# A change to a kernel

A Trainium2 kernel in raw Bass. Each change is traced through the code before it is run; then its result is given, and at the end why.

## The inputs

From the reference program:

~~~python
D_MODEL = 1024
BATCH = 1
SEQ = 128
DEPTH = 1
DEC_BATCH = 1
DEC_SEQ = 512
PAST_LEN = 128
GRID_W = 64
H_ATT = 8
HEAD_DIM = 64
D_ATT = H_ATT * HEAD_DIM
D_HYENA = 512
D_MIX = D_ATT + D_HYENA
D_IN = 3 * D_ATT + 3 * D_HYENA
NA_ROWS = 8
NA_COLS = 16
Q_BLOCK = 128
SHORT_CONV = 3
FILTER_BANDS = 16
EMB_DIM = 1 + 2 * FILTER_BANDS
FILTER_FF = 64
DECAY_TARGET = 1e-2
FAST_DECAY_PCT = 0.3
SLOW_DECAY_PCT = 1.5
MIN_DECAY = math.log(DECAY_TARGET) / SLOW_DECAY_PCT
MAX_DECAY = math.log(DECAY_TARGET) / FAST_DECAY_PCT
N_GROUPS = 4
EXPERTS_PER_GROUP = 4
N_EXPERTS = N_GROUPS * EXPERTS_PER_GROUP
TOP_K = 2
D_EXPERT = 512
N_MOD = 6
EPS = 1e-6
NEG_INF = -1e30
kernel_name = "hybrid_na_hyena_hmoe_diffusion_step"
f32 = jnp.float32
~~~

The reference program's inputs, by name, type and shape:

~~~text
x_prompt: float32 [1, 128, 1024]
x_sample: float32 [1, 512, 1024]
cache_k: float32 [1, 1, 128, 8, 64]
cache_v: float32 [1, 1, 128, 8, 64]
c: float32 [1, 1024]
c_ctx: float32 [1024]
w_ada: float32 [1, 1024, 6144]
b_ada: float32 [1, 6144]
norm1_g: float32 [1, 1024]
w_in: float32 [1, 1024, 3072]
rpb: float32 [1, 8, 15, 31]
conv_w: float32 [1, 3, 1536]
conv_b: float32 [1, 1536]
filt_w1: float32 [1, 33, 64]
filt_b1: float32 [1, 64]
filt_w2: float32 [1, 64, 64]
filt_b2: float32 [1, 64]
filt_w3: float32 [1, 64, 1024]
filt_freq: float32 [1, 64]
hyena_skip: float32 [1, 512]
gnorm_att: float32 [1, 512]
gnorm_hyena: float32 [1, 512]
w_out: float32 [1, 1024, 1024]
norm2_g: float32 [1, 1024]
router_grp_w: float32 [1, 1024, 4]
router_grp_b: float32 [1, 4]
router_exp_w: float32 [1, 1024, 16]
router_exp_b: float32 [1, 16]
w_gate: float32 [1, 16, 1024, 512]
w_up: float32 [1, 16, 1024, 512]
w_down: float32 [1, 16, 512, 1024]
final_g: float32 [1024]
~~~

## The kernel

This version passes the check below. Parts that the changes do not touch are left out, as marked.

~~~python
import math
from contextlib import ExitStack
import numpy as np
import concourse.bass as bass
from concourse import mybir
F32 = mybir.dt.float32
F16 = mybir.dt.float16
F32R = mybir.dt.float32r
I32 = mybir.dt.int32
U32 = mybir.dt.uint32
ALU = mybir.AluOpType
ACT = mybir.ActivationFunctionType
AX = mybir.AxisListType.X
P = 128
D = 1024
KT = D // P
LAT, CTX = 512, 128
TOK = LAT + CTX
NT = TOK // P
CT = NT - 1
H, DH = 8, 64
# ... lines 22 to 27 left out
NE = NG * EPG
# ... lines 29 to 36 left out
CAP = 128
# ... lines 38 to 45 left out
def psum_jobs():
    jobs = []
    turn = [0]
    def add(name, eng, bank=None):
        if bank is None:
            bank = turn[0] % 6
# ... lines 52 to 155 left out
def program(nc, a, outs):
    ctx = ExitStack()
    with ctx:
        def sb(name, shape, dt=F32):
            return ctx.enter_context(nc.sbuf_tensor(name, shape, dt))
        def sem(name):
            return ctx.enter_context(nc.semaphore(name))
        bank = [ctx.enter_context(nc.psum_tensor(f"bank{i}", [P, 512], F32)) for i in range(8)]
# ... lines 164 to 172 left out
        hT = part("hT", 84, [P, KT, TOK], F32)
        hTh, hTl = part("hTh", 64, [P, KT, TOK]), part("hTl", 84, [P, KT, TOK])
        WP = [[part(f"WP{c}{r}", kb, [P, QW]) for r, kb in enumerate(kbs)] for c, kbs in enumerate(WIN_KB)]
        WH = part("WH", 128, [P, HALVES, 4, QW])
        slot_kb = [0, 16, 32, 48, 164, 180]
        slot = [part(f"slot{i}", kb, [P, 4 * QW], F32)[:, :] for i, kb in enumerate(slot_kb)]
        WL = [part(f"WL{i}", kb, [P, 4, QW]) for i, kb in enumerate(slot_kb)]
        big = sb("big", [P, 198 * KB])
        def at(kb, *shape):
            n = int(np.prod(shape))
            v = big[:, int(kb * KB):int(kb * KB) + n]
            if len(shape) == 1:
                return v
            names = "abcd"[:len(shape)]
            return v.rearrange(f"p ({' '.join(names)}) -> p {' '.join(names)}",
                               **{x: s for x, s in zip(names[1:], shape[1:])})
        x = at(64, NT, D)
        s_flt, d_flt = at(104, NT, CH), at(114, NT, CH)
        dec = at(124, NT, CH)
        zf = at(134, TOK)
        mw3 = at(136.5, 2 * CH)
        mh = [at(140.5, TOK), at(143, TOK)]
        KR, KI = at(147, NT, CH), at(157, NT, CH)
        mtmp = [at(167, TOK), at(169.5, TOK)]
        fbuf = at(172, 2, CH)
        xn = at(178, NT, D)
# ... lines 199 to 206 left out
        hyoT = at(104, CB, TOK)
        sq = at(178, CB, TOK)
        t1 = at(140, 2, TOK)
        QT, KTt = at(114.25, CB, TOK), at(124.5, CB, TOK)
# ... lines 211 to 220 left out
        attT = at(186, CB, TOK)
        gt1 = at(84, 2, D)
        G2 = at(92, 2, D)
        SH2 = [at(180, D), at(100, D)]
        wtmp = at(122.25, 2, 2, 512)
        h2 = at(130.5, 2, D)
        h2T = at(138.5, 2, KT, P)
        xg = at(84, 2, D)
        hid = at(104, FE)
        sil = at(106, FE)
# ... lines 231 to 237 stand in the diff
        mrow = [at(151, 2, 512)[0:2], at(108, 2, 512)[0:2]]
        g2row = at(112, 512)[0:2]
        ckT = sb("ckT", [P, CB, P])
        craw = at(176, CH)
        cv = at(196, CH)
        cond = sb("cond", [P, KT, 2])
        scond = sb("scond", [P, KT, 2])
        csig = sb("csig", [P, KT, 2])
        mcol = sb("mcol", [P, 2, KT, 2])
        g1c = sb("g1c", [P, KT])
        cwb = sb("cwb", [P, 3, CB, 4])
        chn = sb("chn", [P, 3, CB])
        mlp_c = sb("mlp_c", [FF, 3])
        mlp_f = sb("mlp_f", [FF, 2])
        w12 = sb("w12", [FF, 2, FF])
        bmask = sb("bmask", [P, NT])
        maskb = sb("maskb", [P, 3, 3 * NA_COLS])
        dftp = sb("dftp", [P, 4, P])
# ... lines 256 to 262 stand in the diff
        rmx = sb("rmx", [P, 4])
        nmx = sb("nmx", [P, 4])
        rsum = sb("rsum", [P, 4])
        rinv = sb("rinv", [P, 4])
# ... lines 267 to 282 stand in the diff
        drained = {"act": sem("act_bank_drained"), "dve": sem("dve_bank_drained")}
        chunk_in = [sem(f"chunk_in{i}") for i in range(NRING)]
        in_mlp, in_dec, in_cond, in_small, in_x, in_base, in_ctx = (
            sem(n) for n in ("in_mlp", "in_dec", "in_cond", "in_small", "in_x", "in_base", "in_ctx"))
# ... lines 287 to 289 left out
        gt1_in, g2_in, sh2_in, tail_in = sem("gt1_in"), sem("g2_in"), sem("sh2_in"), sem("tail_in")
# ... lines 291 to 311 left out
        epsb = sb("epsb", [P, 1])
# ... lines 313 to 316 left out
        gather_go = sem("gather_go")
        sel_ok, idx_full, idx_ok = sem("sel_ok"), sem("idx_full"), sem("idx_ok")
# ... lines 319 to 321 left out
        used = [sem(f"weight_used_{w}") for w in ("gate", "up", "down")]
        xgT_full, xh_ok, xl_ok = sem("xgT_full"), sem("xgT_high_ok"), sem("xgT_low_ok")
        sil_ok, hid_ok = sem("silu_ok"), sem("hid_ok")
# ... lines 325 to 331 stand in the diff
        strip_ok = sem("strip_ok")
        y_cpA, y_cpD = sem("y_copied_act"), sem("y_copied_dve")
        f_cmb, f_rt, f_ok, f_out = sem("f_cmb"), sem("f_rt"), sem("f_ok"), sem("f_out")
        def full(eng, *name):
            eng.wait_ge(pe_full, JOB[name] + 1)
            return bank[JOBS[JOB[name]][1]]
# ... lines 338 to 341 left out
        def wait_past(eng, sema, count):
            if not isinstance(count, int) or count > 0:
                eng.wait_ge(sema, count)
        def win_high(act, c, r):
            i = PROJ[c][1]
            act.wait_ge(chunk_in[i % NRING], 16 * (i // NRING + 1))
            act.copy(WP[c][r][:, :], slot[i % NRING][:, r * QW:(r + 1) * QW]).then_inc(wp_high, 1)
# ... lines 349 to 353 left out
        def expert_steps(eng, p, step):
            for m in range(3):
                step(p, m // 2, m % 2, m)
            with eng.Fori(1, pairs - 2) as i:
                step(p, i, 1)
                step(p, i + 1, 0)
            for m in range(NE - 3, NE + 1):
                step(p, m // 2, m % 2, m)
# ... lines 362 to 370 left out
        def turned_h2(act, b):
            for g in range(2):
# ... lines 373 to 375 left out
                drain(act.copy(h2T[:, b % 2, 4 * g:4 * g + 4, :].rearrange("p a b -> p (a b)"), bk[:, :]), "h2T", b, g)
# ... lines 377 to 385 left out
        pairs = NE // 2
        block = ctx.enter_context(nc.Block())
        @block.sync
        def _(sp):
            sp.dma_start(zf[0:EMB, :], a["zf"]).then_inc(in_mlp, 16)
            sp.dma_start(w12[0:EMB, 0, :], a["w1"]).then_inc(in_mlp, 16)
            sp.dma_start(w12[:, 1, :], a["w2"]).then_inc(in_mlp, 16)
            sp.dma_start(mlp_c[:, :], a["mlp_c"]).then_inc(in_mlp, 16)
            sp.dma_start(mw3[0:FF, :], a["w3"]).then_inc(in_mlp, 16)
            def load_chunk(i):
                if i >= NRING:
                    full(sp, *LAST_JOB[i - NRING])
# ... lines 398 to 400 left out
                sp.dma_start(chunk_view(i), src).then_inc(chunk_in[i % NRING], 16)
            load_chunk(0)
            sp.dma_start(dec, a["dec"].rearrange("(t p) n -> p t n", p=P)).then_inc(in_dec, 16)
            sp.dma_start(bmask[:, :], a["bmask"]).then_inc(in_dec, 16)
            load_chunk(1)
            sp.dma_start(x, a["x"].rearrange("(t p) n -> p t n", p=P)).then_inc(in_x, 16)
            load_chunk(2)
            sp.dma_start(dftp[:, :, :], a["dftp"]).then_inc(in_dft, 16)
            for i in range(3, NCH):
                load_chunk(i)
            full(sp, "V", NT - 1)
            sp.dma_start(x, a["x"].rearrange("(t p) n -> p t n", p=P)).then_inc(in_x, 16)
            wg, wu, wd = a["w_gate"], a["w_up"], a["w_down"]
            def load_expert(e, s, ended=None):
                for j, w in enumerate((wg, wu, wd)):
                    if ended is not None:
                        sp.wait_ge(used[j], ended * 4)
                    src = w[bass.ds(e, 1), :, :] if not isinstance(e, int) else w[e:e + 1, :, :]
                    n = 512 if j < 2 else 1024
                    src = src.rearrange("a (k p) n -> p (a k) n", p=P)
                    sp.dma_start(slot[3 * s + j].rearrange("p (k n) -> p k n", n=n), src)\
                      .then_inc(ew_in[3 * s + j], 16)
            full(sp, *LAST_JOB[-1])
            load_expert(0, 0)
            sp.wait_ge(h2_ok, NT)
            load_expert(1, 1)
            with sp.Fori(1, pairs) as i:
                for s in range(2):
                    load_expert(i * 2 + s, s, i * 2 + (s - 1))
            sp.wait_ge(route_ok, 1)
            v = sp.value_load(over[0:1, 0:1])
            with sp.If(v > 0):
                with sp.Fori(1, NT) as t:
# ... lines 434 to 439 stand in the diff
            sp.wait_ge(f_out, 16 * NT)
            sp.wait_ge(kv_out, 32)
        @block.gpsimd
        def _(pool):
            n_chain = [0]
            def link(ins):
                n_chain[0] += 1
                ins.then_inc(pool_chain, 1)
                pool.wait_ge(pool_chain, n_chain[0])
# ... lines 449 to 452 left out
            link(pool.affine_select(out=tri[:, :], in_=ones[:, :], compare_op=ALU.is_gt, fill=0.0,
                                    base=0, pattern=[[1, P]], channel_multiplier=-1))
            pool.memset(over[:, :], 0).then_inc(consts_ok, 1)
# ... lines 456 to 462 stand in the diff
            for r in range(ROWS):
                pool.dma_start(base[r * NA_COLS:(r + 1) * NA_COLS].rearrange("p h r c -> p h (r c)"),
                               a["rpb"][:, :, (NA_ROWS - 1 - r) * 3 * NA_COLS:(2 * NA_ROWS - 1 - r) * 3 * NA_COLS])\
                    .then_inc(in_base, 16)
            link(pool.memset(Tm, 0.0))
            pool.wait_ge(in_small, 5 * 16)
            pool.wait_ge(in_base, 16 * ROWS)
            def load_modulations():
# ... lines 471 to 474 left out
                for c in range(2):
                    for dst, v, s_in in ((gt1[:, c, :], 2, gt1_in), (G2[:, c, :], 4, g2_in), (SH2[c], 3, sh2_in)):
                        pool.dma_start(dst, m_dram[c:c + 1, v * D:(v + 1) * D].rearrange("a n -> (a n)")
                                       .partition_broadcast(P)).then_inc(s_in, 16)
            for u in range(CT * H):
# ... lines 480 to 483 left out
                kind = 0 if b == 0 else 2 if b == CT - 1 else 1
                for j, t in enumerate(kts):
# ... lines 486 to 488 left out
                    in1 = maskb[:, kind, dt * NA_COLS:(dt + 1) * NA_COLS].unsqueeze(1)\
                        .broadcast_to([P, NA_ROWS, NA_COLS])
# ... lines 491 to 499 left out
            for b in range(NT):
                for n in range(2):
# ... lines 502 to 504 left out
                    link(pool.tensor_tensor(w, w, gt1[:, b // CT, n * 512:(n + 1) * 512], ALU.mult))
# ... lines 506 to 510 left out
            pool.wait_ge(h2_out[0], 16 * 3)
            pool.wait_ge(h2_out[1], 16 * 2)
            def gather(n, s):
                pool.wait_ge(idx_ok, n + 1)
# ... lines 515 to 522 stand in the diff
                                   .partition_broadcast(P)).then_inc(tail_in, 16)
                pool.dma_start(fg, a["fg"].partition_broadcast(P)).then_inc(tail_in, 16)
            def one_pass(p, then=None):
                for s in range(2):
# ... lines 527 to 556 stand in the diff
            def link(ins):
                n_chain[0] += 1
                ins.then_inc(act_chain, 1)
                act.wait_ge(act_chain, n_chain[0])
# ... lines 561 to 572 left out
            for layer in range(2):
                act.wait_ge(sin_arg, layer + 1)
                act.activation(mh[layer][0:FF, :], mtmp[0][0:FF, :], ACT.Sin).then_inc(sin_ok, 1)
                if layer == 0:
                    b = full(act, "ckT")
                    drain(act.copy(ckT[:, :, :].rearrange("p a b -> p (a b)"), b[:, :]), "ckT")
# ... lines 579 to 581 left out
            for t in range(NT):
                link(act.activation(xn[:, t, :], x[:, t, :], ACT.Square, scale=1.0 / 32.0,
                                    accum_out=ss[:, 0, t:t + 1]))
            act.wait_ge(consts_ok, 2)
            act.activation(ss[:, 1, :], ss[:, 0, :], ACT.Sqrt, bias=epsb[:, :]).then_inc(x_rt, 1)
            for kt in range(NT):
                for ri, K in enumerate((KR, KI)):
                    b = full(act, "kf", kt, ri)
                    drain(act.copy(K[:, kt, :], b[:, :]), "kf", kt, ri)
                if kt == 0:
                    act.wait_ge(x_rs, 1)
                act.activation(xn[:, kt, :], x[:, kt, :], ACT.Copy, scale=ss[:, 2, kt:kt + 1]).then_inc(xn_ok, 1)
# ... lines 594 to 596 left out
            for k in range(KT):
                have(act, "xT", k)
                act.copy(hTh[:, k, 0:LAT], hT[:, k, 0:LAT]).then_inc(hTh_ok, 1)
# ... lines 600 to 602 left out
            act.copy(hTh[:, :, LAT:TOK], hT[:, :, LAT:TOK]).then_inc(hTh_ok, 1)
            for c in range(3):
                for cb in range(CB):
# ... lines 606 to 611 left out
                    drain(act.copy(dst, b[:, :].rearrange("p (b r c) -> p b r c", r=ROWS, c=NA_COLS)), "hy", c, cb)
# ... lines 613 to 617 left out
                drain(act.copy(ustrip[:, :, LAT + 2:LAT + 2 + CTX],
                               b[:, :].rearrange("p (a n) -> p a n", n=CTX)), "hyp", c)
                have(act, "hyp", c)
                for cb in range(CB):
# ... lines 622 to 624 left out
                    act.activation(dst, ustrip[:, cb, 1:UW - 2], ACT.Identity, scale=cwb[:, HYROW[c], cb, 1:2],
                                   bias=cwb[:, HYROW[c], cb, 3:4]).then_inc(tap_ok, 1)
            for t in range(NT):
                b = full(act, "zT", t)
                drain(act.copy(zt[:, t, :], b[:, :]), "zT", t)
# ... lines 630 to 652 left out
            for cb in range(CB):
                act.activation(hyoT[:, cb, :], hyoT[:, cb, :], ACT.Copy, scale=chn[:, 1, cb:cb + 1]).then_inc(hg_ok, 1)
            have(act, "invp")
            act.dma_start(cv, a["cv"]).then_inc(in_ctx, 16)
            for ch, dst, scale in (("q", QT, DH ** -0.5), ("k", KTt, 1.0)):
                for cb in range(CB):
                    b = full(act, ch, cb)
                    drain(act.activation(dst[:, cb, 0:LAT], b[:, :], ACT.Copy, scale=scale), ch, cb)
# ... lines 661 to 666 left out
                drain(act.activation(dst[:, :, LAT:TOK], b[:, :].rearrange("p (a n) -> p a n", n=CTX), ACT.Copy,
                                     scale=scale), ch + "p")
            for t in range(NT):
                b = full(act, "V", t)
                drain(act.copy(V[:, t, :], b[:, :]), "V", t)
            b = full(act, "nk")
            drain(act.copy(nkb, b[:, :]), "nk")
            have(act, "nk")
            act.dma_start(outs["v"], V[:, CT, :]).then_inc(kv_out, 16)
# ... lines 676 to 684 left out
            def probs_turned(u):
# ... lines 686 to 689 left out
                drain(act.copy(PT[:, u % 2, 0:nk, :].rearrange("p a b -> p (a b)"), b[:, 0:nk * P]), "pt", u)
# ... lines 691 to 701 left out
            act.activation(ss[:, 6, :], ss[:, 5, :], ACT.Sqrt, scale=1.0 / CH, bias=epsb[:, :]).then_inc(att_rt, 1)
            att_squares(NT - 1)
            have(act, "ast", NT - 1)
            act.activation(ss[:, 4, :], ss[:, 3, :], ACT.Sqrt, scale=1.0 / CH, bias=epsb[:, :]).then_inc(att_rt, 1)
            for b in range(NT + 2):
                if b > 1:
                    turned_h2(act, b - 2)
                if b < NT:
                    act.wait_ge(wt2_ok, 2 * b + 2)
                    link(act.activation(sqd, x[:, b, :], ACT.Square, scale=1.0 / 32.0, accum_out=ss[:, 0, b:b + 1]))
                    act.activation(ss[:, 1, b:b + 1], ss[:, 0, b:b + 1], ACT.Sqrt, bias=epsb[:, :]).then_inc(n_rt, 1)
            act.wait_ge(route_e, 1)
            act.activation(R[:, 1, :, 0:NG], R[:, 0, :, 0:NG], ACT.Exp).then_inc(route_a, 1)
            act.wait_ge(route_e, 2)
            act.activation(R[:, 9, :, 0:1], R[:, 8, :, 0:1], ACT.Exp).then_inc(route_a, 1)
            def high_parts(w, n, s, freed, count):
                act.wait_ge(ew_in[3 * s + w], (n - s) * 8 + 16)
                for r in range(4):
                    if freed is not None:
                        wait_past(act, freed, count + (r + 1))
                    act.copy(WH[:, high_half(w, s), r, :], quarter(s, w, r)).then_inc(high_ok[w], 1)
            def rows_high(n):
                for g in range(2):
                    act.wait_ge(xgT_full, n * 2 + (g + 1))
                    act.copy(xgTh[:, 4 * g:4 * g + 4, :].rearrange("p a b -> p (a b)"), bank[g][:, :]).then_inc(xh_ok, 1)
            def step(p, i, s, m=None):
                n = (i + p * pairs) * 2 + s
                if m == 0:
                    high_parts(1, n, s, None, 0)
                elif m == 1:
                    high_parts(1, n, s, used[0], (n - 1) * 4)
                elif m != NE:
                    high_parts(1, n, s, used[2], (n - 2) * 4)
                if m != NE:
                    act.wait_ge(used[0], n * 4 + 4)
                    wait_past(act, hid_ok, n)
                    act.activation(sil, bank[2][:, :], ACT.Silu).then_inc(sil_ok, 1)
                if m != 0:
                    act.wait_ge(hidT_full, n)
                    act.copy(hidTh[:, :, :].rearrange("p a b -> p (a b)"), bank[4][:, :]).then_inc(hh_ok, 1)
                    if m == NE:
                        high_parts(2, n - 1, 1 - s, used[1], (n - 1) * 4)
                    else:
                        high_parts(2, n - 1, 1 - s, used[0], n * 4)
                if m is None or m + 1 < NE:
                    rows_high(n + 1)
                    high_parts(0, n + 1, 1 - s, used[1], n * 4)
                if m != 0:
# ... lines 750 to 758 stand in the diff
            def one_pass(p):
                wait_past(act, used[2], p * (NE * 4))
                high_parts(0, p * NE, 0, None, 0)
# ... lines 762 to 779 stand in the diff
                    link(act.activation(sqd, x[:, q, :], ACT.Square, scale=1.0 / 32.0, accum_out=ss[:, 0, q:q + 1]))
                    act.activation(ss[:, 1, q:q + 1], ss[:, 0, q:q + 1], ACT.Sqrt, bias=epsb[:, :]).then_inc(f_rt, 1)
        @block.vector
        def _(dve):
            n_chain = [0]
            def link(ins):
                n_chain[0] += 1
                ins.then_inc(dve_chain, 1)
                dve.wait_ge(dve_chain, n_chain[0])
# ... lines 789 to 805 left out
            for layer in range(2):
# ... lines 807 to 809 left out
                for i, (lo, hi) in enumerate(((0, LAT), (LAT, TOK))):
# ... lines 811 to 837 left out
            drain(dve.scalar_tensor_tensor(out=mcol[:, 0], in0=mc[:, 1], scalar=1.0,
                                           in1=g1c[:, :].unsqueeze(2).broadcast_to([P, KT, 2]),
# ... lines 840 to 842 left out
            dve.reciprocal(ss[:, 2, :], ss[:, 1, :]).then_inc(x_rs, 1)
# ... lines 844 to 846 left out
            def input_low(k):
                dve.wait_ge(hTh_ok, k + 1)
                part = (slice(None), k, slice(0, LAT)) if k < KT else (slice(None), slice(None), slice(LAT, TOK))
# ... lines 850 to 931 left out
            drain(dve.tensor_copy(ss[:, 5, :], b[:, 0:NT]), "hst")
            have(dve, "hst")
            dve.tensor_copy(rsh[:, 1, :], ss[:, 5, :]).then_inc(hrt, 1)
            for r in range(4):
                win_low(dve, 5, r)
            def scores(u):
# ... lines 938 to 943 left out
                else:
                    dve.wait_ge(tm_ok, CT * H)
# ... lines 946 to 973 left out
            def stat(b):
                bk = full(dve, "ast", b)
                drain(dve.tensor_copy(ss[:, 3, b:b + 1], bk[:, b:b + 1]), "ast", b)
# ... lines 977 to 990 left out
            link(dve.reciprocal(rsh[:, 1, :], ss[:, 6, :]))
            dve.wait_ge(att_rt, 2)
            link(dve.reciprocal(rsh[:, 0, :], ss[:, 4, :]))
            def modulated(b):
                c = b // CT
                dve.wait_ge(n_rt, b + 1)
                link(dve.reciprocal(ss[:, 2, b:b + 1], ss[:, 1, b:b + 1]))
# ... lines 998 to 1000 left out
                link(dve.scalar_tensor_tensor(out=h2[:, b % 2, :], in0=x[:, b, :], scalar=ss[:, 2, b:b + 1],
# ... lines 1002 to 1006 left out
            dve.wait_ge(in_small, 80)
# ... lines 1008 to 1029 left out
            def r4(i):
                return R[:, i, :, 0:NG]
            def r1(i):
                return R[:, i, :, 0:1]
            def over4(v):
                return v.broadcast_to([P, NT, NG])
            def first_max(val, mx, out, tmp, low):
                link(dve.tensor_reduce(mx, val, AX, ALU.max))
                link(dve.tensor_tensor(out, val, over4(mx), ALU.is_equal))
                link(dve.scalar_tensor_tensor(out=tmp, in0=out, scalar=-float(NG),
                                              in1=iota[:, 0:NG].unsqueeze(1).broadcast_to([P, NT, NG]),
                                              op0=ALU.mult, op1=ALU.add))
                link(dve.tensor_reduce(low, tmp, AX, ALU.min))
# ... lines 1043 to 1047 left out
            prod = R[:, 10].rearrange("p t (g j) -> p t g j", j=EPG)
            link(dve.tensor_tensor(prod, el, r4(3).unsqueeze(3).broadcast_to([P, NT, NG, EPG]), ALU.mult))
            link(dve.tensor_reduce(r4(6), prod.rearrange("p t g j -> p t j g"), AX, ALU.add))
# ... lines 1051 to 1053 left out
            dve.tensor_tensor(r1(8), r1(12), r1(2), ALU.subtract).then_inc(route_e, 1)
            A1, A2, A = R[:, 13], R[:, 14], R[:, 15]
            for dst, j1 in ((A1, 7), (A2, 11)):
                link(dve.tensor_tensor(dst.rearrange("p t (g j) -> p t g j", j=EPG),
# ... lines 1058 to 1063 stand in the diff
            have(dve, "rank")
            link(dve.scalar_tensor_tensor(out=rankm[:, :, :], in0=rk, scalar=1.0, in1=A, op0=ALU.add, op1=ALU.mult))
# ... lines 1066 to 1077 stand in the diff
                    part = slice(4 * g, 4 * g + 4)
                    dve.tensor_tensor(xgTl[:, part, :].rearrange("p a b -> p (a b)"), bank[g][:, :],
                                      xgTh[:, part, :].rearrange("p a b -> p (a b)").bitcast(F32), ALU.subtract)\
                       .then_inc(xl_ok, 1)
# ... lines 1082 to 1086 left out
            def step(p, i, s, m=None):
                n = (i + p * pairs) * 2 + s
                more = m is None or m + 2 < NE
                if more:
                    slots_of(n + 2, i * 2 + (s + 2), s)
                if m != NE:
                    low_parts(1, n, s)
                if m != 0:
                    dve.wait_ge(hh_ok, n)
                    dve.tensor_tensor(hidTl[:, :, :].rearrange("p a b -> p (a b)"), bank[4][:, :],
                                      hidTh[:, :, :].rearrange("p a b -> p (a b)").bitcast(F32), ALU.subtract)\
                       .then_inc(hl_ok, 1)
                    low_parts(2, n - 1, 1 - s)
                if m != NE:
                    dve.wait_ge(used[1], n * 4 + 4)
# ... lines 1102 to 1108 stand in the diff
                    low_parts(0, n + 1, 1 - s)
                if m != 0:
                    dve.wait_ge(used[2], n * 4)
                    wait_past(dve, y_out[1 - s], (n - 1 - (1 - s)) * 8)
                    dve.tensor_copy(yout[:, 1 - s, 512:1024], bank[6][:, :]).then_inc(y_cpD, 1)
            def rest_of_routing():
                dve.wait_ge(route_a, 2)
                link(dve.tensor_reduce(r1(5), r4(1), AX, ALU.add))
                link(dve.reciprocal(r1(5), r1(5)))
                link(dve.tensor_scalar(r1(2), r1(9), 1.0, None, ALU.add))
                link(dve.reciprocal(r1(2), r1(2)))
# ... lines 1120 to 1135 stand in the diff
                dve.wait_ge(consts_ok, 2)
                dve.tensor_scalar(over[0:1, 0:1], R[0:1, 12, 0, 0:1], float(CAP), None, ALU.is_gt).then_inc(route_ok, 1)
            def one_pass(p, then=None):
                for s in range(2):
# ... lines 1140 to 1142 left out
                if then is not None:
# ... lines 1144 to 1146 left out
                expert_steps(dve, p, step)
            one_pass(0, rest_of_routing)
            v = dve.value_load(over[0:1, 0:1])
            with dve.If(v > 0):
                with dve.Fori(1, NT) as p:
                    dve.tensor_scalar(rankm[:, :, :], rankm[:, :, :], -float(CAP), None, ALU.add).then_inc(shifted, 1)
# ... lines 1153 to 1168 stand in the diff
                                             op0=ALU.mult, op1=ALU.mult).then_inc(f_ok, 1)
        @block.tensor
        def _(pe):
            def open_bank(*name):
# ... lines 1173 to 1176 left out
                return bank[JOBS[j][1]]
            def close(ins):
                ins.then_inc(pe_full, 1)
            def group(out, terms, start=True):
                for i, (l, r) in enumerate(terms):
                    ins = pe.matmul(out, l, r, start=(i == 0), stop=(i == len(terms) - 1))
                return ins
# ... lines 1184 to 1190 left out
            def ada(j):
                W = chunk(("ada", j)).rearrange("p (k n) -> p k n", n=512)
                b = open_bank("ada", j)
                close(group(b[0:2, :], [(scond[:, k, :], W[:, k, :]) for k in range(KT)]))
            def col(j):
# ... lines 1196 to 1198 left out
                b = bank[JOBS[JOB[("mcol",)]][1]]
# ... lines 1200 to 1208 left out
            for layer in range(2):
# ... lines 1210 to 1212 left out
                for i, (lo, hi) in enumerate(((0, LAT), (LAT, TOK))):
# ... lines 1214 to 1237 left out
            for kt in range(NT):
                for ri, src in enumerate((s_flt, d_flt)):
                    b = open_bank("kf", kt, ri)
                    if kt < CT:
                        close(group(b[:, :], [(F[:, ri, t, kt * P:(kt + 1) * P], src[:, t, :]) for t in range(CT)]))
# ... lines 1243 to 1334 left out
            def scores(u):
                b, h = u // H, u % H
                hp, pair = h % 2 * DH, h // 2
                bk = open_bank("s", u)
                q = QT[hp:hp + DH, pair, b * P:(b + 1) * P]
                kc = ckT[hp:hp + DH, pair, :] if b < CT else KTt[hp:hp + DH, pair, LAT:TOK]
                ins = pe.matmul(bk[:, 0:P], q, kc, start=True, stop=True)
                kts = key_tiles(b)
                if kts:
                    ins = pe.matmul(bk[:, P:P * (1 + len(kts))], q,
                                    KTt[hp:hp + DH, pair, kts[0] * P:(kts[-1] + 1) * P], start=True, stop=True)
# ... lines 1346 to 1352 left out
            def values(u):
                b, h = u // H, u % H
                cols = slice(h * DH, (h + 1) * DH)
                hp, pair = h % 2 * DH, h // 2
# ... lines 1357 to 1359 left out
                vs = [cv[:, cols]] if b < CT else [V[:, CT, cols]]
                vs += [V[:, t, cols] for t in key_tiles(b)]
                ins = group(bank[6][hp:hp + DH, pair * P:(pair + 1) * P], [(v, PT[:, u % 2, j, :]) for j, v in enumerate(vs)])
# ... lines 1363 to 1383 left out
            def route(b):
# ... lines 1385 to 1392 left out
                close(group(bk[:, 0:NG + NE], [(h2T[:, b % 2, k, :], rw[:, k, :]) for k in range(KT)]))
            pe.wait_ge(in_small, 80)
            for b in range(NT):
                for n in range(2):
                    for job, src, k0 in (("wa", attT, 0), ("wh", hyoT, CB)):
                        bk = open_bank(job, b, n)
                        close(group(bk[:, :], [(src[:, cb, b * P:(b + 1) * P], Ws[n][:, k0 + cb, :])
# ... lines 1400 to 1404 left out
            A = R[:, 15]
# ... lines 1406 to 1408 left out
            for q in range(NT - 1):
                ins = pe.matmul(bk[:, (q + 1) * NE:NT * NE], ones[:, :],
                                A[:, q, :].unsqueeze(1).broadcast_to([P, NT - 1 - q, NE]), start=False, stop=q == NT - 2)
            close(ins)
            bk = open_bank("total")
# ... lines 1414 to 1422 stand in the diff
                for g in range(2):
                    for j in range(4):
                        ins = turn(bank[g][:, j * P:(j + 1) * P], xg[:, s, (4 * g + j) * P:(4 * g + j + 1) * P])
                    ins.then_inc(xgT_full, 1)
            def step(p, i, s, m=None):
                n = (i + p * pairs) * 2 + s
                if m != NE:
                    pe.wait_ge(xl_ok, n * 2 + 2)
                for w, freed in ((0, sil_ok), (1, hid_ok)):
                    if m == NE:
                        break
                    wait_past(pe, freed, n)
                    for r in range(4):
                        pe.wait_ge(low_ok[w], n * 4 + (r + 1))
                        for k in range(2):
                            cols = slice(k * FE, (k + 1) * FE)
                            ins = products(bank[2 + w][:, :], (xgTh[:, 2 * r + k, :], xgTl[:, 2 * r + k, :]),
                                           (WH[:, high_half(w, s), r, cols], WL[3 * s + w][:, r, cols]),
                                           r == 0 and k == 0, r == 3 and k == 1)
                        ins.then_inc(used[w], 1)
                    if w == 0 and m != 0:
                        turn_hidden(n)
                if m == NE:
                    turn_hidden(n)
                if m is None or m + 2 < NE:
                    numbers(n + 2, s)
                if m is None or m + 1 < NE:
                    turn_rows(n + 1, 1 - s)
                if m != 0:
                    pe.wait_ge(hl_ok, n)
                    wait_past(pe, y_cpA, n - 1)
                    wait_past(pe, y_cpD, n - 1)
                    for f in range(FE // P):
                        pe.wait_ge(low_ok[2], (n - 1) * 4 + (f + 1))
                        for half in range(2):
                            cols = slice(half * 512, (half + 1) * 512)
                            ins = products(bank[5 + half][:, :], (hidTh[:, f, :], hidTl[:, f, :]),
                                           (WH[:, high_half(2, 1 - s), f, cols], WL[3 * (1 - s) + 2][:, f, cols]),
                                           f == 0, f == 3)
                        ins.then_inc(used[2], 1)
            def turn_hidden(n):
                pe.wait_ge(hid_ok, n)
                wait_past(pe, hl_ok, n - 1)
                for f in range(FE // P):
                    ins = turn(bank[4][:, f * P:(f + 1) * P], hid[:, f * P:(f + 1) * P])
                ins.then_inc(hidT_full, 1)
            def one_pass(p):
# ... lines 1470 to 1473 left out
                expert_steps(pe, p, step)
# ... lines 1475 to 1477 left out
            with pe.If(v > 0):
                with pe.Fori(1, NT) as p:
                    one_pass(p)
def constants():
    f = np.float32
    feats, decs = [], []
    lo, hi = math.log(1e-2) / 1.5, math.log(1e-2) / 0.3
    deltas = np.abs(np.linspace(lo, hi, CH))
    fb = np.linspace(1e-4, 15, 16)[:, None]
    for L in (LAT, CTX):
        t = np.linspace(0.0, 1.0, L)[None, :]
        w = 2.0 * np.pi * np.arange(L)[None, :] / L
        feats.append(np.concatenate([t, np.cos(fb * w), -np.sin(fb * w)], axis=0))
        decs.append(np.exp(-t.T * deltas[None, :]))
    bmask = np.ones((P, NT))
    bmask[0, 0] = bmask[0, CT] = 0.0
    def transforms(L):
        n, k = np.arange(L)[:, None], np.arange(L)[None, :]
        th = np.pi * ((2 * k + 1) * n % (4 * L)) / (2 * L) * 1.0
        th = 2 * np.pi * ((2 * k + 1) * n % (4 * L)) / (4 * L)
        return np.cos(th), -np.sin(th)
# ... lines 1499 to 1501 left out
    dft = np.stack([np.stack([tiles(c), tiles(s)], 1).reshape(P, -1),
                    np.stack([tiles(c.T / LAT), tiles(s.T / LAT)], 1).reshape(P, -1)])
    c, s = transforms(CTX)
    dftp = np.stack([c, s, c.T / CTX, s.T / CTX], 1)
    maskb = np.full((P, 3, 3 * NA_COLS), -1e30)
    for kind, b in enumerate((0, 1, LAT // P - 1)):
        for p in range(P):
            qc = b * NA_COLS + p % NA_COLS
            cs = min(max(qc - NA_COLS // 2, 0), GRID_W - NA_COLS)
            kc = (b - 1) * NA_COLS + np.arange(3 * NA_COLS)
            maskb[p, kind, (kc >= cs) & (kc < cs + NA_COLS)] = 0.0
    return {
# ... lines 1514 to 1520 stand in the diff
    from concourse.bass_utils import run_bass_kernel_spmd
    g = {k: np.asarray(v) for k, v in inp.items()}
    def cols(v):
        return v.reshape(-1, P).T
    latent = g["x_sample"][0].reshape(ROWS, CT, NA_COLS, D).transpose(1, 0, 2, 3).reshape(LAT, D)
    taps = np.stack([*g["conv_w"][0], g["conv_b"][0]], 0)
    padded = np.pad(g["rpb"][0], ((0, 0), (0, 0), (NA_COLS, NA_COLS)))
    shifted = np.stack([padded[:, :, NA_COLS - 1 - c:4 * NA_COLS - 1 - c] for c in range(NA_COLS)], 0)
    arrays = {
        "x": np.concatenate([latent, g["x_prompt"][0]], 0),
        "cond": np.stack([cols(g["c"][0]), cols(g["c_ctx"])], 2),
        "ck": g["cache_k"][0, 0].reshape(CTX, CH), "cv": g["cache_v"][0, 0].reshape(CTX, CH),
        "w_ada": g["w_ada"][0], "b2": np.broadcast_to(g["b_ada"], (2, 6 * D)), "w_in": g["w_in"][0],
        "w_out": g["w_out"][0], "w_gate": g["w_gate"][0], "w_up": g["w_up"][0], "w_down": g["w_down"][0],
        "g1c": cols(g["norm1_g"][0]), "g2r": np.broadcast_to(g["norm2_g"], (2, D)), "fg": g["final_g"],
        "cwb": np.stack([taps[:, (c - WX0) * CH:(c - WX0 + 1) * CH].reshape(4, CB, P).transpose(2, 1, 0) for c in HY], 1),
        "chn": np.stack([cols(g["hyena_skip"][0]), cols(g["gnorm_hyena"][0]), cols(g["gnorm_att"][0])], 1),
        "w1": g["filt_w1"][0], "w2": g["filt_w2"][0], "w3": g["filt_w3"][0],
        "mlp_c": np.stack([g["filt_b1"][0], g["filt_b2"][0], g["filt_freq"][0]], 1),
        "rw": np.concatenate([g["router_grp_w"][0], g["router_exp_w"][0]], 1),
        "rb": np.concatenate([g["router_grp_b"][0], g["router_exp_b"][0]], 0),
# ... lines 1542 to 1546 left out
    for name, v in arrays.items():
        v = np.ascontiguousarray(v)
        sent["in_" + name] = v
        a[name] = nc.dram_tensor("in_" + name, v.shape, mybir.dt.from_np(v.dtype), kind="ExternalInput").ap()
    shapes = {"y": (TOK, D), "k": (CTX, CH), "v": (CTX, CH)}
    outs = {n: nc.dram_tensor("out_" + n, s, F32, kind="ExternalOutput").ap() for n, s in shapes.items()}
    program(nc, a, outs)
    r = run_bass_kernel_spmd(nc, [sent], core_ids=[0]).results[0]
    y = r["out_y"]
    ys = y[:LAT].reshape(CT, ROWS, NA_COLS, D).transpose(1, 0, 2, 3).reshape(1, LAT, D)
    kv = (1, 1, CTX, H, DH)
    return y[LAT:].reshape(1, CTX, D), ys, r["out_k"].reshape(kv), r["out_v"].reshape(kv)
~~~

## The check

Each version is built for the chip and then run in the instruction-level simulator with its race detector on. The run must end, and the outputs must be finite and agree with the reference within bounds. A version can fail by a data race, a semaphore race, a deadlock, NaN or inf, wrong values, a read of memory that it has not written, or a refusal by the build. The simulator fills memory that was never written with NaN and refuses most reads of bytes that still belong to an earlier tile. The race detector takes semaphore waits and drains, with what follows from them, as order. Queue order serves between TensorE's matmuls and transposes, except in the row-tile case below; on another engine it does not order a compute instruction's write after an earlier compute instruction's read, whatever the distance. It also counts as data races, when nothing orders them, two engines on one PSUM bank and 32-partition quadrant, reads included; two matmuls from different row tiles of one tiling mode into one bank and quadrant; and two Pool instructions in which different Q7 cores both read or both write the same 16 partitions, the cores being counted from each operand's start partition. A wait on an engine's compute instruction covers its earlier compute instructions. Most reads of SBUF or PSUM bytes last written under another tensor's name are refused, padding included.

## Change 1, to the kernel above

~~~diff
--- before.py
+++ after.py
@@ -231,7 +231,7 @@
         yout = at(108, 2, D)
         gt2 = at(116, 2, D)
         fg = at(124, D)
-        ya, yb = at(0, NT, D), at(20, NT, D)
+        yab = at(0, NT, 2, D)
         sqd = at(147, D)
         ident = sb("ident", [P, P])
         b_buf = [at(147, 2, 512)[0:2], at(104, 2, 512)[0:2]]
@@ -256,7 +256,9 @@
         ones = sb("ones", [P, P])
         tri = sb("tri", [P, P])
         iota = sb("iota", [P, P], F16)
-        tid = sb("tid", [P, NT], F16)
+        tid = sb("tid", [P, 2, NT], F16)
+        dest = sb("dest", [P, NT, NE], F16)
+        pair = sb("pair", [P, 2, NT, 2], F16)
         rw = sb("rw", [P, KT, NG + NE])
         rb = sb("rb", [P, NG + NE])
         ss = sb("ss", [P, 8, NT])
@@ -267,16 +269,15 @@
         lg = sb("lg", [P, NT, NG + NE])
         R = at(151, 16, NT, NE)
         rankm = sb("rankm", [P, NT, NE])
-        posf = sb("posf", [P, 2, NT])
-        posi = sb("posi", [P, 2, NT], I32)
         wts = sb("wts", [P, 2, NT])
         over = sb("over", [1, 1], I32)
         rsh = sb("rsh", [P, 2, NT])
         sel = at(160, 2, NT, P // 2).bitcast(F16)
-        idx = sb("idx", [P, 2], I32)
+        idx = sb("idx", [P, 2, 2], I32)
+        sidx = sb("sidx", [P, 2], I32)
         m_dram = nc.dram_tensor("m_scratch", [2, 6 * D], F32).ap()
         h2_dram = nc.dram_tensor("h2_scratch", [TOK, D], F32).ap()
-        y_dram = nc.dram_tensor("y_scratch", [NT * NE * P, D], F32).ap()
+        y_dram = nc.dram_tensor("y_scratch", [2 * P + 2 * TOK, D], F32).ap()
         hTh_ok, hTl_ok = sem("hT_high_ok"), sem("hT_low_ok")
         wp_high, wp_low = sem("w_in_high_ok"), sem("w_in_low_ok")
         pe_full = sem("pe_bank_full")
@@ -325,7 +326,7 @@
         hidT_full, hh_ok, hl_ok = sem("hidT_full"), sem("hidT_high_ok"), sem("hidT_low_ok")
         y_out = [sem("y_out0"), sem("y_out1")]
         yab_in = [sem(f"results_in{t}") for t in range(NT)]
-        f_a, f_b, f_c = sem("first_weighted"), sem("results_summed"), sem("gated")
+        f_a, sidx_ok, dest_ok = sem("first_weighted"), sem("scatter_idx_ok"), sem("dest_ok")
         g2row_in, pn_ok = sem("g2row_in"), sem("probs_normed")
         osq_ok, osum_ok, hsum_ok = sem("osq_ok"), sem("osum_ok"), sem("hsum_ok")
         stores_ok = sem("stores_ok")
@@ -434,6 +435,10 @@
                     with sp.Fori(0, pairs) as i:
                         for s in range(2):
                             load_expert(i * 2 + s, s, (t * pairs + i) * 2 + (s - 1))
+            sp.wait_ge(stores_ok, 1)
+            table = y_dram[2 * P:2 * P + 2 * TOK, :].rearrange("(k t p) n -> p t k n", k=2, p=P)
+            for t in range(NT):
+                sp.dma_start(yab[:, t], table[:, t]).then_inc(yab_in[t], 16)
             for t in range(NT):
                 sp.wait_ge(f_ok, t + 1)
                 sp.dma_start(outs["y"][t * P:(t + 1) * P, :], x[:, t, :]).then_inc(f_out, 16)
@@ -456,7 +461,7 @@
             pool.dma_start(rw[:, :, :], a["rw"].rearrange("(k p) n -> p k n", p=P)).then_inc(in_small, 16)
             pool.dma_start(rb[:, :], a["rb"].partition_broadcast(P)).then_inc(in_small, 16)
             pool.dma_start(iota[:, :], a["iota"]).then_inc(in_small, 16)
-            pool.dma_start(tid[:, :], a["tid"]).then_inc(in_small, 16)
+            pool.dma_start(tid[:, :, :], a["tid"]).then_inc(in_small, 16)
             pool.dma_start(maskb[:, :, :], a["maskb"]).then_inc(in_small, 16)
             have(pool, "invp")
             have(pool, "hst")
@@ -515,8 +520,15 @@
                 wait_past(pool, xgT_full, n * 2 - 2)
                 pool.sem_inc(gather_go, 1)
                 pool.indirect_dma_start(out=xg[:, s, :], out_offset=None, in_=h2_dram,
-                                        in_offset=bass.IndirectOffsetOnAxis(ap=idx[:, s:s + 1].bitcast(U32), axis=0))\
+                                        in_offset=bass.IndirectOffsetOnAxis(ap=idx[:, s, 0:1].bitcast(U32), axis=0))\
                     .then_inc(xg_in[s], 16)
+            def scatter(n, s):
+                pool.wait_ge(sidx_ok, n + 1)
+                pool.wait_ge(y_cpA, n + 1)
+                pool.wait_ge(y_cpD, n + 1)
+                pool.sem_inc(gather_go, 1)
+                pool.indirect_dma_start(out=y_dram, out_offset=bass.IndirectOffsetOnAxis(ap=sidx[:, s:s + 1].bitcast(U32), axis=0),
+                                        in_=yout[:, s, :], in_offset=None).then_inc(y_out[s], 16)
             def load_tail():
                 for c in range(2):
                     pool.dma_start(gt2[:, c, :], m_dram[c:c + 1, 5 * D:6 * D].rearrange("a n -> (a n)")
@@ -527,30 +539,22 @@
                     gather(p * NE + s, s)
                 if then is not None:
                     then()
-                with pool.Fori(0, pairs - 1) as i:
-                    for s in range(2):
-                        gather((i + p * pairs) * 2 + (s + 2), s)
+                expert_steps(pool, p, step)
+                for s in range(2):
+                    pool.wait_ge(y_out[s], (p + 1) * (pairs * 16))
+            def step(p, i, s, m=None):
+                n = (i + p * pairs) * 2 + s
+                if m is None or m + 2 < NE:
+                    gather(n + 2, s)
+                if m != 0:
+                    scatter(n - 1, 1 - s)
             one_pass(0, load_tail)
             pool.wait_ge(route_ok, 1)
             v = pool.value_load(over[0:1, 0:1])
             with pool.If(v > 0):
                 with pool.Fori(1, NT) as p:
                     one_pass(p)
-            pool.wait_ge(stores_ok, 1)
-            def results(table):
-                for t in range(NT):
-                    for k, buf in enumerate((ya, yb)):
-                        pool.indirect_dma_start(out=buf[:, t, :], out_offset=None, in_=table,
-                                                in_offset=bass.IndirectOffsetOnAxis(ap=posi[:, k, t:t + 1].bitcast(U32), axis=0))\
-                            .then_inc(yab_in[t], 16)
-            with pool.If(v > 0):
-                results(y_dram)
-            with pool.Else():
-                results(y_dram[0:NE * P, :])
-            pool.wait_ge(tail_in, 48)
-            for t in range(NT):
-                pool.wait_ge(f_b, t + 1)
-                pool.tensor_tensor(yb[:, t, :], yb[:, t, :], gt2[:, t // CT, :], ALU.mult).then_inc(f_c, 1)
+            pool.sem_inc(stores_ok, 1)
         @block.scalar
         def _(act):
             n_chain = [0]
@@ -750,9 +754,6 @@
                     act.wait_ge(used[2], n * 4)
                     wait_past(act, y_out[1 - s], (n - 1 - (1 - s)) * 8)
                     act.copy(yout[:, 1 - s, 0:512], bank[5][:, :]).then_inc(y_cpA, 1)
-                    act.wait_ge(y_cpA, n)
-                    act.wait_ge(y_cpD, n)
-                    act.dma_start(y_dram[bass.ds((n - 1) * P, P), :], yout[:, 1 - s, :]).then_inc(y_out[1 - s], 16)
             full(act, "rt", NT - 1)
             act.wait_ge(h2_out[0], 16 * 3)
             act.wait_ge(h2_out[1], 16 * 2)
@@ -762,18 +763,15 @@
                 rows_high(p * NE)
                 act.wait_ge(route_ok, 1)
                 expert_steps(act, p, step)
-                for s in range(2):
-                    act.wait_ge(y_out[s], (p + 1) * (pairs * 16))
             one_pass(0)
             v = act.value_load(over[0:1, 0:1])
             with act.If(v > 0):
                 with act.Fori(1, NT) as p:
                     one_pass(p)
-            act.copy(ss[:, 7, :], ss[:, 6, :]).then_inc(stores_ok, 1)
             for t in range(NT + 1):
                 if t < NT:
-                    act.wait_ge(yab_in[t], 32)
-                    act.activation(ya[:, t, :], ya[:, t, :], ACT.Copy, scale=wts[:, 0, t:t + 1]).then_inc(f_a, 1)
+                    act.wait_ge(yab_in[t], 16)
+                    act.activation(yab[:, t, 0], yab[:, t, 0], ACT.Copy, scale=wts[:, 0, t:t + 1]).then_inc(f_a, 1)
                 if t > 0:
                     q = t - 1
                     act.wait_ge(f_cmb, t)
@@ -1058,6 +1056,10 @@
                                        r4(3).unsqueeze(3).broadcast_to([P, NT, NG, EPG]),
                                        r4(j1).unsqueeze(2).broadcast_to([P, NT, NG, EPG]), ALU.mult))
             dve.tensor_tensor(A, A1, A2, ALU.add).then_inc(assigned, 1)
+            for s in range(2):
+                link(dve.tensor_copy(pair[:, s, :, 0], tid[:, 0, :]))
+            link(dve.scalar_tensor_tensor(out=dest[:, :, :], in0=A2, scalar=float(TOK),
+                                          in1=tid[:, 1, :].unsqueeze(2).broadcast_to([P, NT, NE]), op0=ALU.mult, op1=ALU.add))
             bk = full(dve, "rank")
             rk = R[:, 10]
             drain(dve.tensor_copy(rk, bk[:, 0:NT * NE].rearrange("p (t e) -> p t e", e=NE)), "rank")
@@ -1066,12 +1068,17 @@
             link(dve.tensor_scalar(rankm[:, :, :], rankm[:, :, :], -1.0, None, ALU.add))
             def slots_of(n, e, s):
                 wait_past(dve, idx_full, n - 1)
+                dve.tensor_copy(pair[:, s, :, 1:2], dest[:, :, bass.ds(e, 1)]).then_inc(dest_ok, 1)
                 dve.tensor_tensor(sel[:, s], iota[:, :].unsqueeze(1).broadcast_to([P, NT, P]),
                                   rankm[:, :, bass.ds(e, 1)].broadcast_to([P, NT, P]), ALU.is_equal).then_inc(sel_ok, 1)
             def numbers(n, s):
                 dve.wait_ge(idx_full, n + 1)
                 wait_past(dve, xg_in[s], (n - s) * 8)
-                dve.tensor_copy(idx[:, s:s + 1], bank[7][:, 0:1]).then_inc(idx_ok, 1)
+                dve.tensor_copy(idx[:, s, :], bank[7][:, 0:2]).then_inc(idx_ok, 1)
+            def keep_rows(n, s):
+                dve.wait_ge(idx_ok, n + 1)
+                wait_past(dve, y_out[s], (n - s) * 8)
+                dve.tensor_scalar(sidx[:, s:s + 1], idx[:, s, 1:2], tid[:, 0, s:s + 1], None, ALU.max).then_inc(sidx_ok, 1)
             def rows_low(n):
                 for g in range(2):
                     dve.wait_ge(xh_ok, n * 2 + (g + 1))
@@ -1102,7 +1109,10 @@
                     dve.wait_ge(sil_ok, n + 1)
                     wait_past(dve, hidT_full, n)
                     dve.tensor_tensor(hid, sil, bank[3][:, :], ALU.mult).then_inc(hid_ok, 1)
+                if m != NE:
+                    keep_rows(n, s)
                 if more:
+                    dve.wait_ge(sidx_ok, n + 1)
                     numbers(n + 2, s)
                 if m is None or m + 1 < NE:
                     rows_low(n + 1)
@@ -1120,16 +1130,6 @@
                 w1 = wts[:, 0, :].unsqueeze(2)
                 link(dve.tensor_tensor(w1, r1(2), r1(5), ALU.mult))
                 link(dve.tensor_tensor(wts[:, 1, :].unsqueeze(2), w1, r1(9), ALU.mult))
-                row, more = R[:, 9], R[:, 11]
-                link(dve.scalar_tensor_tensor(out=row, in0=iota[:, 0:NE].unsqueeze(1).broadcast_to([P, NT, NE]),
-                                              scalar=float(P), in1=rk, op0=ALU.mult, op1=ALU.add))
-                for p in range(1, NT):
-                    link(dve.tensor_scalar(more, rk, float(p * CAP), float(NE * P - CAP), ALU.is_ge, ALU.mult))
-                    link(dve.tensor_tensor(row, row, more, ALU.add))
-                for k, Ak in enumerate((A1, A2)):
-                    link(dve.tensor_tensor(Ak, Ak, row, ALU.mult))
-                    link(dve.tensor_reduce(posf[:, k, :].unsqueeze(2), Ak, AX, ALU.add))
-                link(dve.tensor_copy(posi[:, :, :], posf[:, :, :]))
                 bk = full(dve, "total")
                 drain(dve.tensor_reduce(R[:, 12, 0, 0:1], bk[:, 0:NE], AX, ALU.max), "total")
                 have(dve, "total")
@@ -1153,16 +1153,16 @@
                     dve.wait_ge(shifted, p)
                     one_pass(p)
             dve.wait_ge(tail_in, 48)
-            for t in range(NT + 2):
+            for t in range(NT + 1):
                 if t < NT:
                     dve.wait_ge(f_a, t + 1)
-                    dve.scalar_tensor_tensor(out=yb[:, t, :], in0=yb[:, t, :], scalar=wts[:, 1, t:t + 1], in1=ya[:, t, :],
-                                             op0=ALU.mult, op1=ALU.add).then_inc(f_b, 1)
-                if 0 < t <= NT:
-                    dve.wait_ge(f_c, t)
-                    dve.tensor_tensor(x[:, t - 1, :], x[:, t - 1, :], yb[:, t - 1, :], ALU.add).then_inc(f_cmb, 1)
-                if t > 1:
-                    q = t - 2
+                    first, second = yab[:, t, 0], yab[:, t, 1]
+                    link(dve.scalar_tensor_tensor(out=second, in0=second, scalar=wts[:, 1, t:t + 1], in1=first,
+                                                  op0=ALU.mult, op1=ALU.add))
+                    link(dve.tensor_tensor(second, second, gt2[:, t // CT, :], ALU.mult))
+                    dve.tensor_tensor(x[:, t, :], x[:, t, :], second, ALU.add).then_inc(f_cmb, 1)
+                if t > 0:
+                    q = t - 1
                     dve.wait_ge(f_rt, q + 1)
                     link(dve.reciprocal(ss[:, 2, q:q + 1], ss[:, 1, q:q + 1]))
                     dve.scalar_tensor_tensor(out=x[:, q, :], in0=x[:, q, :], scalar=ss[:, 2, q:q + 1], in1=fg,
@@ -1414,9 +1414,10 @@
             close(group(bk[:, 0:NE], [(ones[:, :], A[:, t, :]) for t in range(NT)]))
             have(pe, "rank")
             def numbers(n, s):
+                pe.wait_ge(dest_ok, n + 1)
                 pe.wait_ge(sel_ok, n + 1)
                 wait_past(pe, idx_ok, n)
-                group(bank[7][:, 0:1], [(sel[:, s, t, :], tid[:, t:t + 1]) for t in range(NT)]).then_inc(idx_full, 1)
+                group(bank[7][:, 0:2], [(sel[:, s, t, :], pair[:, s, t, :]) for t in range(NT)]).then_inc(idx_full, 1)
             def turn_rows(n, s):
                 pe.wait_ge(xg_in[s], (n - s) * 8 + 16)
                 wait_past(pe, xl_ok, n * 2)
@@ -1514,7 +1515,7 @@
         "zf": np.concatenate(feats, 1).astype(f), "dec": np.concatenate(decs, 0).astype(f),
         "bmask": bmask.astype(f), "dft": dft.astype(f), "dftp": dftp.astype(f), "maskb": maskb.astype(f),
         "iota": np.tile(np.arange(P, dtype=np.float16), (P, 1)),
-        "tid": (np.arange(NT)[None, :] * P + np.arange(P)[:, None]).astype(np.float16),
+        "tid": (np.arange(NT)[None, None, :] * P + np.arange(P)[:, None, None] + 2 * P * np.arange(2)[None, :, None]).astype(np.float16),
     }
 def kernel(**inp):
     import concourse.bacc as bacc
~~~

### Trace

1. Hunks in order.
- `ya`, `yb` become `yab = at(0, NT, 2, D)`.
- `tid` grows to [P,2,NT]; `dest` [P,NT,NE] and `pair` [P,2,NT,2] are new, all F16.
- `posf`, `posi` go; `idx` becomes [P,2,2]; `sidx` [P,2] is new; `y_dram` has 256+1280 = 1536 rows.
- Semaphores `f_b`, `f_c` give way to `sidx_ok`, `dest_ok`.
- SP waits on `stores_ok` and loads `yab[:, t]` with five plain DMAs, `yab_in[t]` += 16.
- Pool: `tid` load, new gather index slice, new `scatter`, `expert_steps`, closing `y_out` waits, `sem_inc(stores_ok)`; the result gathers and gate multiply go.
- ACT: the stores to `y_dram` and their waits go; it waits for 16 on `yab_in`.
- DVE: fills `pair` and `dest`, two-column `numbers`, new `keep_rows`, no position arithmetic, tail folded into three operations.
- PE: `numbers` writes bank 7 columns 0:2 and waits on `dest_ok`.
- Host: `tid` adds 256 in its second plane.

2. Space. `yab` takes 5*2*1024*4 = 40960 bytes, the same 0 to 40 KB as before. Named tensors change by +10 (`tid`), +160, +40, +8 (`idx`), +8 (`sidx`), -80: +146 bytes. `big` takes 198 KiB of about 208. The printed small tensors, each rounded up to 32 bytes: constants and modulation (`cond` to `maskb`, without `ckT`) 1792, `dftp` 2048, `ckT` 2048, `ident`, `ones`, `tri`, `iota` 1792, `tid`, `dest`, `pair` 256, `rw`, `rb`, `ss` 896, the four softmax columns 128, `lg` and `rankm` 736, `wts`, `over`, `rsh` 160, `idx`, `sidx`, `epsb` 96. That is 9952 against 10240. Declarations in left-out lines are not countable; the printed ones fit.

3. Are the index values right? `tid[p,0,t] = 128t+p`, `tid[p,1,t] = 128t+p+256`. `dest = A2*640 + tid[:,1]` lies in 256..1535. The largest, 639+256+640 = 1535, is below 2048, so F16 holds it exactly. For an expert that is a token's first choice A2 is 0 and the row is 256+token; for the second it is 896+token. SP's view `"(k t p) n -> p t k n"` from row 256 places k=0 at 256+128t+p and k=1 640 rows on. `wts[:, 0]` scales k=0 and `wts[:, 1]` k=1. Consistent.

4. Empty capacity rows: the matmul gives 0 in both columns. Gather takes row 0. `keep_rows` takes max(0, `tid[:,0,s]`) = 128s+p, in 0..255, while a real destination is at least 256, so max keeps it. No index repeats within one scatter, as the Trainium skill's DMA page demands of indirect scatters.

5. Do scatters in flight together share rows? Scatter n uses dump rows of parity s; scatter n+1 uses the other parity. Real rows are one per (token, choice). Scatter n+2 reuses the dump rows: it waits `y_cpA >= n+3`, and that copy waited `y_out[s]` for scatter n. Example: scatter 2 follows the copy of expert 2 (ACT step n=3), whose wait is (3-1-0)*8 = 16, scatter 0 complete. Adjacent scatters 0 and 1 stay unordered but write disjoint rows. The destination operand spans all of `y_dram`; a checker that charges the whole operand would object, and nothing printed says it does.

6. `pair`: DVE writes column 0 twice under `link`, after the printed `dve.wait_ge(in_small, 80)`. `slots_of(n)` writes column 1 after `idx_full >= n-1`: for n=2, one completion, PE's numbers(0) finished with half 0. PE waits `dest_ok >= n+1` and `sel_ok >= n+1`. The source `dest` was written under `link`; A2 too. Closed. Do other uses of the name `pair` spoil it? PE's `scores` and `values` assign it inside their own functions, so the tensor survives; left-out lines cannot be checked.

7. Operands: F16 `sel` and F16 `pair`, F32 output of two columns in bank 7, one accumulation group. `sidx` is a `tensor_scalar` with an F16 [P,1] pointer scalar beside an int32 stream. The Trainium skill's page on DVE scalar operands allows a pointer scalar of its own dtype; values up to 1535 are exact in fp32. SBUF inputs all start at partition 0. `idx[:, s, :]` from `bank[7][:, 0:2]` has one PSUM input.

8. `idx` life. `numbers(n+2)` overwrites the half that `keep_rows(n)` reads. In `step`, `keep_rows(n, s)` then `dve.wait_ge(sidx_ok, n + 1)` precede it; `xg_in[s]` covers the gather's read. At a pass boundary steps 14 and 15 have no such wait. Does numbers(16) race with keep_rows(14)? Between them stand the `shifted` increment and `dve.wait_ge(shifted, p)`, which cover DVE's earlier instructions. Closed. The read in keep_rows follows `idx_ok >= n+1`.

9. `sidx` and `yout`. keep_rows(2,0) waits `y_out[0] >= 16`; keep_rows(14,0) waits 112 = seven scatters, experts 0..12. Both copy halves wait likewise before overwriting `yout`. Scatter waits `sidx_ok`, `y_cpA`, `y_cpD`. One scatter per semaphore is in flight, so no partial counts mix.

10. Deadlock? Pool issues gather 0, gather 1, the tail, gather 2, gather 3, scatter 0, gather 4, scatter 1. DVE step 2 blocks in keep_rows(2) for scatter 0. Pool reaches it after gather 3, needing `idx_ok >= 4`, made in DVE step 1, and `xgT_full >= 4`, both groups of rows 0 and 1, PE step 0. Scatter 0 needs `y_cpD >= 1` (end of DVE step 1) and `y_cpA >= 1` (ACT step 1), both after PE's down products in step 1. Those need `low_ok[2]` and `hl_ok` from DVE step 1 only. Middle, n=8: keep_rows(8) needs scatter 6, issued in Pool step 7 after gather 9; numbers(9) is in DVE step 7. No cycle. Last: m=16 has no gather, scatter(15,1); totals are 8*16 = 128 per parity, matching `(p + 1) * (pairs * 16)`. The Fori covers n=3..12 and the last loop 13..16.

11. Overflow passes: `rankm` drops by 128 each pass, each token falls once in 0..127, `dest` stays. Without overflow pass 0 writes all 1280 table rows. SP therefore reads no unwritten row.

12. `yab` over slots 0, 1 and part of 2. SP waits `stores_ok`, incremented after Pool's waits for every scatter, hence after all copies, down products and high/low parts. The removed ACT waits at pass end are replaced by those of Pool. `gather_go` gets further increments; no wait on it is printed.

13. Tail. ACT waits `yab_in[t] >= 16`, one DMA each, scales `yab[:, t, 0]`, increments `f_a`. DVE waits `f_a >= t+1`, which through ACT covers the landing of `yab[:, t, 1]`. Sum and gating are linked; the `tail_in` wait of 48 covers `gt2`. The add to x increments `f_cmb`; ACT squares x[q] after `f_cmb >= q+1`; DVE rescales x[q] after `f_rt >= q+1`, and SP stores after `f_ok`. Five trips, plus a sixth for q=4. `wts` reaches ACT through `route_ok`.

14. Weighing. Values, reuse waits and progress all close. The riskiest new access is the pair of unordered scatters into one DRAM tensor, closed by the parity dump rows of `tid[:, 0, s:s + 1]` and the unique destinations. A whole-operand reading of the scatter's destination is the main remaining doubt; the tight space and the F16 scalar come after. The forecast is a pass.

Verdict before the run: it passes the check (chance of passing: 77 in 100).

### Result

The version passed the check. It also gave the right result on a Trainium2 chip.

## Why change 1 passed

A near version failed with a data race:

~~~text
RaceCondition: Single-core race (core 0)
WRITE(y_scratch) without proper synchronization with prior op WRITE(y_scratch) that updates y_out0 to 128, but this WRITE only waited on y_out0 >= 112. Both are SDMA packets (numbered per (queue, engine) ring, over the whole run, in the order their producers registered them): prior is packets on SWDGE queue 0 (qPoolDynamic) engines 8,9,10,11,12,13,14,15 (#57 on engine 0); current is packets on SWDGE queue 0 (qPoolDynamic) engines 8,9,10,11,12,13,14,15 (#58 on engine 0): the two DMAs spray these bytes over their engines differently (or the simulator does not know which engine moves which byte o [cut]
[cut]
~~~

From that version to this one:

~~~diff
--- before.py
+++ after.py
@@ -278,5 +278,5 @@
         m_dram = nc.dram_tensor("m_scratch", [2, 6 * D], F32).ap()
         h2_dram = nc.dram_tensor("h2_scratch", [TOK, D], F32).ap()
-        y_dram = nc.dram_tensor("y_scratch", [1 + 2 * TOK, D], F32).ap()
+        y_dram = nc.dram_tensor("y_scratch", [2 * P + 2 * TOK, D], F32).ap()
         hTh_ok, hTl_ok = sem("hT_high_ok"), sem("hT_low_ok")
         wp_high, wp_low = sem("w_in_high_ok"), sem("w_in_low_ok")
@@ -437,5 +437,5 @@
                             load_expert(i * 2 + s, s, (t * pairs + i) * 2 + (s - 1))
             sp.wait_ge(stores_ok, 1)
-            table = y_dram[1:1 + 2 * TOK, :].rearrange("(k t p) n -> p t k n", k=2, p=P)
+            table = y_dram[2 * P:2 * P + 2 * TOK, :].rearrange("(k t p) n -> p t k n", k=2, p=P)
             for t in range(NT):
                 sp.dma_start(yab[:, t], table[:, t]).then_inc(yab_in[t], 16)
@@ -1079,5 +1079,5 @@
                 dve.wait_ge(idx_ok, n + 1)
                 wait_past(dve, y_out[s], (n - s) * 8)
-                dve.tensor_copy(sidx[:, s:s + 1], idx[:, s, 1:2]).then_inc(sidx_ok, 1)
+                dve.tensor_scalar(sidx[:, s:s + 1], idx[:, s, 1:2], tid[:, 0, s:s + 1], None, ALU.max).then_inc(sidx_ok, 1)
             def rows_low(n):
                 for g in range(2):
@@ -1516,5 +1516,5 @@
         "bmask": bmask.astype(f), "dft": dft.astype(f), "dftp": dftp.astype(f), "maskb": maskb.astype(f),
         "iota": np.tile(np.arange(P, dtype=np.float16), (P, 1)),
-        "tid": (np.arange(NT)[None, None, :] * P + np.arange(P)[:, None, None] + np.arange(2)[None, :, None]).astype(np.float16),
+        "tid": (np.arange(NT)[None, None, :] * P + np.arange(P)[:, None, None] + 2 * P * np.arange(2)[None, :, None]).astype(np.float16),
     }
 def kernel(**inp):
~~~

The easiest break is between adjacent scatters. Pool issues `scatter(n - 1, 1 - s)` one after another. Up to scatter 14 each waits on a `y_cpD` copy that DVE makes after `keep_rows(n, s)`, whose `y_out[s]` wait covers scatter n-2, the one before. The last step skips `keep_rows`, so nothing makes scatter 15 wait for scatter 14. The Trainium skill's DMA page orders DMAs only by the completion semaphore, so their destinations must be disjoint.

Real destinations are unique: 256..1535 from `dest`. An expert's empty capacity rows give 0, and `tid[:, 0, s:s + 1], None, ALU.max` turns that into 128s+p. These are rows 0..127 for even experts and 128..255 for odd ones. The next scatter of the same parity follows `wait_past(dve, y_out[s], (n - s) * 8)`.

The near version copied `idx[:, s, 1:2]` unchanged into `sidx`, so empty rows of every expert went to row 0 of a `1 + 2 * TOK` table. Its message names a write that takes `y_out0` to 128, the eighth even scatter (expert 14), and a write that had waited only for 112, which is the wait of `keep_rows(14, 0)`. The second is scatter 15, the only one that can follow scatter 14 without a wait for 128. The four differing places make room for 256 dump rows and split them by parity. The table read skipped row 0, so that race would likely have spoiled only unread bytes on a chip; not run.

The trace in hindsight. Step 5 decided it, with step 4's 128s+p. Its "Adjacent scatters 0 and 1 stay unordered" is false: scatter 1 waits `y_cpD >= 2`, and DVE makes that copy in step 2 after `keep_rows(2, 0)` has waited for scatter 0. In pass 0 only the pair 14 and 15 is unordered, and it is the pair in the near version's message.

Step 10 is false in "from DVE step 1 only". Before the down products, PE's step 1 also passes `numbers(3, 1)` and `turn_rows(2, 0)`. The latter waits `xg_in[0]` for (2-0)*8+16 = 32, which is gather 2. Pool issues gather 2 before scatter 0, so there is still no cycle.

Steps 2 and 6 left open unprinted declarations and uses of `pair`; the pass settles that the build fits and the name holds. It also settles that the race checker did not charge each scatter with the whole of `y_dram`, the doubt of steps 5 and 14, and that the F16 pointer scalar of step 7 is accepted. The chip run was correct too.

To carry over. When plain stores become indirect scatters with padded rows, work out where the padding lands: two scatters that no completion wait orders need disjoint destinations, dump rows included, and the Trainium skill's DMA page demands unique indices within one scatter.
